# A change to a kernel

A Trainium2 kernel in raw Bass. Each change is traced through the code before it is run; then its result is given, and at the end why.

## The inputs

From the reference program:

~~~python
D_MODEL = 1024
BATCH = 1
SEQ = 512
DEPTH = 1
HEAD_DIM = 64
SCALE = HEAD_DIM ** -0.5
EPS = 1e-6
NEG = -1e30
DIL_PAIRS = ((128, 1), (512, 4), (2048, 16))
N_DIL_GROUPS = len(DIL_PAIRS)
HEADS_A = 8
WIDTH_A = N_DIL_GROUPS * HEADS_A * HEAD_DIM
OUT_A = HEADS_A * HEAD_DIM
ROT_DIM_A = HEAD_DIM // 4
THETA_PARTIAL = 500000.0
HEADS_B_Q = 8
HEADS_B_KV = 2
WIDTH_B_Q = HEADS_B_Q * HEAD_DIM
WIDTH_B_KV = HEADS_B_KV * HEAD_DIM
OUT_B = WIDTH_B_Q
Q_BLOCK = 128
GRID_W = 64
THETA_AXIAL = 10000.0
N_BRANCHES = 2
IN_COLS = 3 * WIDTH_A + WIDTH_B_Q + 2 * WIDTH_B_KV + N_BRANCHES * D_MODEL
N_EXPERTS = 32
TOP_K = 4
D_FF = 1024
SWIGLU_LIMIT = 7.0
SWIGLU_ALPHA = 1.702
EXPERT_BLOCK = 128
DEPTH_2 = 2
CHUNK = 64
NEG_INF = -1e30
N_BRANCH = 3
BR_WIDTH = 512
SGU_BLOCK = 128
SGU_GROUPS = 8
SGU_GROUP_DIM = BR_WIDTH // SGU_GROUPS
MLA_HEADS = 8
MLA_NOPE = 64
MLA_ROPE = 32
MLA_V = 64
MLA_QK = MLA_NOPE + MLA_ROPE
MLA_Q_RANK = 256
MLA_KV_RANK = 128
ROPE_BASE = 10000.0
def setup_inputs(seed=0):
    out = dict(first_inputs(seed))
    for name, value in second_inputs(seed + 1).items():
        if name != "x":
            out[name + "_2"] = value
    return out
def setup_inputs(seed=0):
    import zlib
    import numpy as np
    out = dict(_drawn_inputs(seed))
    spreads = {}
    factors = {'b_gate': 6.055,
     'kn_a': 4.745,
     'qn_b': 3.036,
     'b_gate_up': 3.193,
     'b_down': 3.562,
     'sgu_ln_b_2': 5.314,
     'mla_q_norm_g_2': 5.081,
     'mla_kv_norm_g_2': 3.425}
    for name, (base, spread) in spreads.items():
        noise = np.random.default_rng([zlib.crc32(name.encode()), seed]).standard_normal(out[name].shape)
        drawn = base * np.exp(spread * noise) if base else spread * noise
        out[name] = __import__('jax').numpy.asarray(drawn.astype(out[name].dtype))
    for name, factor in factors.items():
        out[name] = (out[name] * factor).astype(out[name].dtype)
    return out
~~~

## The kernel

This version passes the check below. Parts that the changes do not touch are left out, as marked.

~~~python
from contextlib import ExitStack
import numpy as np
import concourse.bass as bass
from concourse import mybir
P = 128
S = 512
TT = S // P
D = 1024
E = 64
EPS = 1e-6
NEG = -1e30
ATT_SCALE = E ** -0.5
DILATIONS = ((128, 1), (512, 4), (2048, 16))
GRID_W = 64
NE, TOPK = 32, 4
LIMIT, ALPHA = 7.0, 1.702
BS = 96
LPE = -(-S // BS)
# ... lines 19 to 86 left out
def build(nc, A, out):
    ctx = ExitStack()
    with ctx:
        consts = constant_parts()
        AR = ctx.enter_context(nc.sbuf_tensor("arena", [P, 53200], F32))
# ... lines 92 to 96 left out
        X, HT, W, CON = 0, 4096, 8192, 12288
# ... lines 98 to 128 left out
        names = ("ident_in x0_in x1_in x2_in x3_in x_nat x_done post_in gains_in const_in mask_in grow_in norm_sq norm_ms norm_sd norm_h tr tr_free "
# ... lines 130 to 132 left out
                 "h2_out logit_mm top_rdy top_exp sel_rdy pos_mm addr_rdy listed gathered gmat_rdy table_rdy "
                 "slot_in ch0 ch1 ch2 ch3 ch4 ch5 ch_free xt xt_free gu_rdy gu_out act_g sig_g act_rdy rows_out "
                 "y_rdy rsc_rdy tok_rdy scattered all_out bdown_in comb0 comb1 comb2 comb3 gt_rdy x_out "
# ... lines 136 to 145 left out
        SEM = {n: ctx.enter_context(nc.semaphore(n)) for n in names}
        BASE = 16
        FROM_ZERO = set("gates_out share_in near_out near_in warm gain_mm cleared fill_w ident_in mla_in x0_in x1_in x2_in x3_in x_nat post_in gains_in const_in mask_in grow_in w0_in w1_in wb0_in wb1_in h2_out gb_in gathered slot_in ch0 ch1 ch2 "
# ... lines 149 to 157 left out
        def apart(eng, count):
            if not isinstance(count, int):
                eng.sem_inc(SEM["seen"])
        V, AC, G, PE = nc.vector, nc.scalar, nc.gpsimd, nc.tensor
# ... lines 162 to 245 left out
        def dense_pe(pe, c, k, lhsT, kt, ncols, before=None, moving=None, early=None):
# ... lines 247 to 275 left out
        class Quarters:
# ... lines 277 to 349 left out
            def act(self, act, c, k, f, i, n=512, across=False):
                T, F, w = c.of("T") + k, c.of("F") + f, 256 if across else n // 2
                bank, after, read = ((0, 1, 3), (2, 3, 1), (0, 4, 2), (0, 6, 0))[i]
                act.wait_ge(SEM["part_mm"], up(7 * F + after))
                act.wait_ge(SEM["ev"], up(4 * T - read))
                AC.activation(v(self.parts[i], 2 * w), PS[:, bank, 0:2 * w], ACT.Copy).then_inc(SEM["part_out"], 1)
            def dve(self, dve, c, k, f, i, dst, n=512, across=False):
# ... lines 357 to 363 left out
                bank, after, put = ((1, 2, 1), (2, 5, 3), (None, 6, 4), (3, 7, 4))[i]
                dve.wait_ge(SEM["part_mm"], up(7 * F + after))
# ... lines 366 to 368 left out
            def gated(self, dve, c, i, gates, merged, begun):
                F = c.of("F")
                row, col = ((0, 0), (0, 1), (1, 1), (1, 0))[i]
                bank, after, put = ((1, 2, 1), (2, 5, 3), (None, 6, 4), (3, 7, 4))[i]
                other, to = ((None, 0), (None, 2), (3, 1), (None, 3))[i]
                g, m = (a[:, 2 * row:2 * row + 2, 256 * col:256 * col + 256] for a in (gates, merged))
                dve.wait_ge(SEM["part_mm"], up(7 * F + after))
# ... lines 376 to 1162 left out
        R = SC
# ... lines 1164 to 1172 left out
        ALLR, ALLT, TOK = W + 2640, W + 2640 + LPE * NE, W + 2600
# ... lines 1174 to 1184 left out
        def gather(pool, n):
            pool.wait_ge(SEM["tok_rdy"], up(n))
            apart(pool, n)
            G.indirect_dma_start(out=v(XG, D), out_offset=None, in_=H2D,
                                 in_offset=bass.IndirectOffsetOnAxis(ap=v(TOK, 1).bitcast(U32), axis=0),
                                 bounds_check=S - 1, oob_is_err=False).then_inc(SEM["gathered"], 16)
# ... lines 1191 to 1209 left out
        def router_stage():
# ... lines 1211 to 1247 left out
            def dve_(dve, c):
# ... lines 1249 to 1309 left out
                def rows_of_lists(first, n):
                    nobody, found_, rows_, tokens = (v(o + first, n) for o in (R + 1856, TAB + 1024, ALLR, ALLT))
# ... lines 1312 to 1321 left out
                V.tensor_copy(v(TOK, 1).bitcast(I32), v(ALLT, 1).bitcast(I32)).then_inc(SEM["tok_rdy"], 1)
# ... lines 1323 to 1412 left out
        RSC, BCUR = W + 2561, W + 2564
# ... lines 1414 to 1420 left out
        def expert_stage():
# ... lines 1422 to 1424 left out
            rsc, tok = (v(o, 1).bitcast(I32) for o in (RSC, TOK))
            def column(at, col):
                return AR[:, bass.ds(col + at, 1)].bitcast(I32)
# ... lines 1428 to 1433 left out
            def sp_(sp, c):
# ... lines 1435 to 1452 left out
                sp.wait_ge(SEM["gathered"], 16 * final + 32)
                apart(sp, 16 * final + 32)
            def pe_(pe, c):
# ... lines 1456 to 1459 left out
                def gather_T(n, free=0):
                    pe.wait_ge(SEM["gathered"], 16 * n)
# ... lines 1462 to 1569 left out
                    pe.wait_ge(SEM[f"comb{tt}"], 16)
                    for n in range(2):
                        for k in (2, 3):
                            PE.matmul(PS[:, SUMS[tt] + n], v(DIAG + P * (2 * tt + k - 6), P), v(BIG + 4096 * tt + D * k + 512 * n, 512),
                                      start=(k == 2), stop=False)
                last_rows(0, True)
                last_rows(1, True)
                for tt in (2, 3):
                    two_rows(tt)
                    last_rows(tt, False)
            def act_(act, c):
                act.wait_ge(SEM["first_rdy"], up(1))
                final = last_block(act)
                def copy_T(n):
                    act.wait_ge(SEM["xt"], up(n))
                    apart(act, n)
                    AC.activation(v(XT, D), PS[:, 4:6].rearrange("p a b -> p (a b)"), ACT.Copy).then_inc(SEM["xt_free"], 1)
                copy_T(1)
                act.wait_ge(SEM["gt_mm"], up(1))
                AC.activation(v(GT, S, NE), PS[0:NE, 6], ACT.Copy)
                AC.activation(v(SEL, S, NE, BS), PS[BS:P, 7], ACT.Copy).then_inc(SEM["gt_rdy"], 1)
                with act.Fori(0, final + 1) as j:
                    few = entry(act, FEW, j, 1)
                    def gate(h):
                        act.wait_ge(SEM["act_g"], up(2 * j + h + 1))
                        apart(act, 2 * j + h + 1)
                        AC.activation(v(SG_, 512), v(GS_, 512), ACT.Sigmoid, scale=ALPHA).then_inc(SEM["sig_g"], 1)
                    def rows_ready():
                        act.wait_ge(SEM["ch_free"], up(12 * j + 24))
                        apart(act, 12 * j + 24)
                        act.wait_ge(SEM["rows_out"], up(j))
                        apart(act, j)
                    def rows_of_block(more):
                        for h in range(2):
                            act.wait_ge(SEM["ch_free"], up(12 * j + 16 + 4 * h))
                            apart(act, 12 * j + 16 + 4 * h)
                            last = AC.activation(v(GU_ + 512 * h, 512), PS[:, 4 + h], ACT.Copy)
                            if more:
                                last = AC.activation(v(GV_ + 256 * h, 256), PS[:, 3 - h, 0:256], ACT.Copy)
                            last.then_inc(SEM["gu_out"], 1)
                            gate(h)
                        copy_T(j + 2)
                        rows_ready()
                        AC.activation(v(Y_, 512, HB), PS[0:HB, 6], ACT.Copy)
                        last = AC.activation(v(Y_ + 512, 512, HB), PS[HB:P, 7], ACT.Copy)
                        if more:
                            for g in range(4):
                                last = AC.activation(v(Y_ + 256 * g, 256, QB, HB), PS[QB * g:QB * (g + 1), 7 - g // 2, 0:256], ACT.Copy)
                        last.then_inc(SEM["y_rdy"], 1)
                    with act.If(few > 0):
                        rows_of_block(False)
                    with act.Else():
                        rows_of_block(True)
                    act.wait_ge(SEM["table_rdy"], up(1))
                AC.activation(v(SM + 320, 1), ident[:, 0:1], ACT.Sqrt)
            def dve_(dve, c):
                final = last_block(dve)
                dve.wait_ge(SEM["gathered"], 16)
                V.tensor_copy(tok, column(ALLT, entry(dve, BCOL, 1, LISTS - 1))).then_inc(SEM["tok_rdy"], 1)
                def last_gates():
                    here_last = entry(dve, BCOL, final, LISTS - 1)
                    V.tensor_copy(v(TOKF, 1, BS), column(ALLT, here_last)[0:BS])
                    V.drain()
                    for tt in range(TT):
                        V.tensor_scalar(v(TOKF + 1 + tt, 1, BS), v(TOKF, 1, BS), float(PART), float(-P * PART * tt), ALU.mult, ALU.add)
                    V.drain()
                    dve.wait_ge(SEM["share_in"], 16)
                    for tt in range(TT):
                        last = V.scalar_tensor_tensor(v(SEL + P * tt, P, BS), v(CO["iota_p"], P, BS), v(TOKF + 1 + tt, 1, BS),
                                                      v(SEL + P * tt, P, BS), ALU.is_equal, ALU.mult)
                    last.then_inc(SEM["sel_made"], 1)
                    for i in range(4):
                        V.tensor_scalar(v(DIAG + P * i, P), ident, v(GATES + 8 + 4 * (i // 2) + 2 + i % 2, 1), None, ALU.mult)
                    V.drain().then_inc(SEM["diag_rdy"], 1)
                def block(j, ends):
                    e = entry(dve, BE, j, NE - 1)
                    V.tensor_copy(v(BCUR, 16), dyn(BT + e * 16, 16))
                    if ends:
                        V.drain()
                        last_gates()
# ... lines 1650 to 1660 stand in the diff
                        dve.wait_ge(SEM["gu_rdy"], up(2 * j + h + 1))
                        apart(dve, 2 * j + h + 1)
                        V.tensor_tensor(g, PS[:, 2 * h].rearrange("p (f t) -> p f t", f=4), bias(0), ALU.add)
                        V.drain()
                        V.tensor_scalar(g, g, LIMIT, None, ALU.min).then_inc(SEM["act_g"], 1)
                        V.tensor_tensor(u, PS[:, 2 * h + 1].rearrange("p (f t) -> p f t", f=4), bias(8), ALU.add)
                        V.drain()
                        V.tensor_scalar(u, u, LIMIT, -LIMIT, ALU.min, ALU.max)
                        V.drain()
                        V.scalar_tensor_tensor(v(US_, 512), v(US_, 512), 1.0, v(GS_, 512), ALU.add, ALU.mult)
                        V.drain()
                        dve.wait_ge(SEM["sig_g"], up(2 * j + h + 1))
                        apart(dve, 2 * j + h + 1)
                        V.tensor_tensor(v(AT_ + 512 * h, 512), v(US_, 512), v(SG_, 512), ALU.mult)
                        V.drain().then_inc(SEM["act_rdy"], 1)
                    if not ends:
                        dve.wait_ge(SEM["rows_out"], up(j))
                        apart(dve, j)
                        V.tensor_copy(rsc, column(ALLR, here)).then_inc(SEM["rsc_rdy"], 1)
                with dve.Fori(0, final) as j:
                    block(j, False)
                block(final, True)
            def pool_(pool, c):
                pool.wait_ge(SEM["first_rdy"], up(1))
                G.memset(v(Y_, D, BS), 0.0)
                G.drain()
                final = last_block(pool)
                def next_rows(n):
                    pool.wait_ge(SEM["xt"], up(n - 1))
                    apart(pool, n - 1)
                    gather(pool, n)
                def scatter(n):
                    pool.wait_ge(SEM["y_rdy"], up(n))
                    apart(pool, n)
                    pool.wait_ge(SEM["rsc_rdy"], up(n))
                    apart(pool, n)
                    G.indirect_dma_start(out=YD, out_offset=bass.IndirectOffsetOnAxis(ap=rsc.bitcast(U32), axis=0),
                                         in_=y, in_offset=None,
                                         bounds_check=S * TOPK - 1, oob_is_err=False).then_inc(SEM["scattered"], 16)
                def scatter_over(n):
                    pool.wait_ge(SEM["scattered"], 16 * n)
                    apart(pool, 16 * n)
                    pool.sem_inc(SEM["rows_out"])
                next_rows(2)
                pool.wait_ge(SEM["gt_rdy"], up(1))
                pool.dma_start(GATES_T, v(GT, S, NE)).then_inc(SEM["gates_out"], 16)
                next_rows(3)
                e_last = entry(pool, BE, final, NE - 1)
                pool.wait_ge(SEM["gates_out"], 16)
                pool.dma_start(v(SEL, S, BS), GATES_T[bass.ds(e_last, 1)].rearrange("o t -> (o t)").partition_broadcast(BS)).then_inc(SEM["share_in"], 16)
                pool.wait_ge(SEM["cleared"], 16)
                scatter(1)
                with pool.Fori(1, final) as j:
                    next_rows(j + 3)
                    scatter_over(j)
                    scatter(j + 1)
                scatter_over(final)
                pool.sem_inc(SEM["all_out"])
                pool.wait_ge(SEM["gathered"], final * 16 + 32)
                apart(pool, final * 16 + 32)
            return Stage({}, sp=sp_, pe=pe_, act=act_, dve=dve_, pool=pool_, fenced=False)
        def combine_stage():
            def dve_(dve, c):
                for tt in range(TT):
                    dve.wait_ge(SEM[f"comb{tt}"], 16)
                    weighted_rows(tt, range(4 if tt < 2 else 2))
                    dve.wait_ge(SEM["comb_mm"], up(tt + 1))
                    last = V.tensor_tensor(x3[:, tt], x3[:, tt], PS[:, SUMS[tt]:SUMS[tt] + 2].rearrange("p a b -> p (a b)"), ALU.add)
                    last.then_inc(SEM["x_done"], 1)
                    if tt:
                        norm_pre.mean(dve, c, tt - 1)
                        norm_pre.scale(dve, c, tt - 1)
                norm_pre.mean(dve, c, TT - 1)
                norm_pre.scale(dve, c, TT - 1)
            def act_(act, c):
                for tt in range(TT):
                    norm_pre.square(act, c, tt)
                    norm_pre.root(act, c, tt)
                    if tt:
                        norm_pre.copy(act, c, tt - 1)
# ... lines 1741 to 2367 left out
~~~

## The check

Each version is built for the chip and then run in the instruction-level simulator with its race detector on. The run must end, and the outputs must be finite and agree with the reference within bounds. A version can fail by a data race, a semaphore race, a deadlock, NaN or inf, wrong values, a read of memory that it has not written, or a refusal by the build. The simulator fills memory that was never written with NaN and refuses most reads of bytes that still belong to an earlier tile.

## Change 1, to the kernel above

~~~diff
--- before.py
+++ after.py
@@ -1650,11 +1650,15 @@
                     else:
                         here = entry(dve, BCOL, j, LISTS - 1)
                         after = entry(dve, BCOL, j + 2, LISTS - 1)
-                        dve.wait_ge(SEM["gathered"], 16 * j + 32)
-                        apart(dve, 16 * j + 32)
-                        V.tensor_copy(tok, column(ALLT, after))
-                        V.drain().then_inc(SEM["tok_rdy"], 1)
+                        def tokens_after():
+                            dve.wait_ge(SEM["gathered"], 16 * j + 32)
+                            apart(dve, 16 * j + 32)
+                            V.tensor_copy(tok, column(ALLT, after))
+                            V.drain().then_inc(SEM["tok_rdy"], 1)
+                        V.drain()
                     for h in range(2):
+                        if h and not ends:
+                            tokens_after()
                         g, u, s_ = v2(GS_, 4, P), v2(US_, 4, P), v2(SG_, 4, P)
                         def bias(o):
                             return v(BCUR + o + 4 * h, 4).unsqueeze(2).to_broadcast([P, 4, P])
~~~

### Trace

1. Hunk inventory, one hunk in `block(j, ends)`, non-final branch.
 - The wait on `gathered` (16j+32), its `apart`, the copy `tok <- column(ALLT, after)` and the drain that increments `tok_rdy` move into a local function `tokens_after`.
 - A plain `V.drain()` takes their place before the h loop.
 - `tokens_after()` is called at the start of trip h=1 when `ends` is false. No shape, bank, index or buffer address alters.

2. Does the new `V.drain()` keep BCUR safe? `V.tensor_copy(v(BCUR, 16), dyn(BT + e * 16, 16))` writes the biases, and `bias(0)` and `bias(8)` read them. Formerly the `tok_rdy` drain stood between them. The Trainium skill warns that a same-engine Vector read after write can be stale with nothing between. The added drain separates the pair, so this closes.

3. How many `tok_rdy` increments are there? The router posts 1, the expert prologue posts 2 after `gathered` 16, and block j posts j+3. Blocks 0 to final-1 run `range(2)` with h=1 once each, so each still posts one. `block(final, True)` has `ends` true and skips the call. The total is final+2. Pool asks for `next_rows(2)`, `next_rows(3)`, then j+3 for j from 1 to final-1, the last being final+2. Counts agree.

4. Can the later increment close a cycle at block 0? DVE h=0 waits `gu_rdy` 1 and `sig_g` 1. ACT posts `sig_g` 1 in `gate(0)` after `act_g` 1, before any `rows_ready`. DVE then waits `gathered` 32, which is gather 2. It needs `xt` 1 and `tok_rdy` 2, both from before this point. Block 0 posts `tok_rdy` 3, and pool's `next_rows(3)` goes on. `gates_out`, `share_in` and `scatter(1)` follow that gather in pool, but DVE asks `share_in` only in `last_gates`. ACT's block-0 `rows_ready` asks `rows_out` 0. No cycle appears.

5. Middle trip, j=3. Pool iteration 3 sits in `next_rows(6)` until block 3 reaches h=1; only then does `scatter_over(3)` raise `rows_out` to 3. Does anything ahead of h=1 in block 3 need `rows_out` 3? DVE's own `rows_out` wait stands after the h loop. ACT's is in `rows_ready`, after both gates and `copy_T(5)`. ACT's `sig_g` 7 needs block 2's `rows_ready`, that is `rows_out` 2, given in pool iteration 2 after `next_rows(5)`, whose `tok_rdy` 5 came from block 2's h=1. Gather 5 is what DVE awaits with `gathered` 80, and it needs only that same `tok_rdy` 5 and `xt` 4. The chain descends in j.

6. Could PE need gather j+3 inside block j? The PE loop is left out. ACT's `copy_T(j + 2)` pairs with transpose j+2, and the final total, 16·final+32, makes j+2 the largest at j=final. With that pairing block j needs gather j+2, enabled by block j-1.

7. Last trips: block final-1 posts `tok_rdy` final+2 at h=1, so pool's last `next_rows` ends, then `scatter_over(final-1)` and `scatter(final)`. The `rsc_rdy` copy still follows the h loop. It closes.

8. Is TOK overwritten while a gather reads its offsets? The copy still follows `gathered` 16j+32. Gather j+3 cannot be issued before `tok_rdy` j+3, so no other DMA can fill the count; the full increment means gather j+2 has ended. The skill's caution on two DMAs sharing one semaphore is therefore met. The drain carries the increment, so pool sees a finished TOK.

9. Did the early `gathered` wait protect h=0's writes of GS_, US_ or AT_? It orders DVE after pool's gather j+2, hence after `xt` j+1, a PE event feeding block j+1 minus one, that is block j's input. `gu_rdy` 2j+1 comes from PE matmuls on that same input, so the h=0 wait covers the PE side. ACT's reading of US_ or SG_ is not ordered by gathering; `act_g` and `sig_g` order it.

10. Are `after` and `here` still valid at h=1? `here` already lives past the h loop to the `rsc` copy. No printed line between rewrites `after`; the body of `entry` is left out. The copy's neighbours are the `act_rdy` drain before and its own drain after. Operands are the same SBUF columns, legal for VectorE.

11. Weighing: no fault is found. The riskiest new place is pool stalled at `next_rows(j+3)` while rows wait on `scatter_over(j)`. It closes because `dve.wait_ge(SEM["rows_out"], up(j))` and ACT's `rows_ready()` come after the point that posts `tok_rdy`. Unseen PE and SP lines leave a small doubt. The forecast is a pass.

Verdict before the run: it passes the check (chance of passing: 89 in 100).

### Result

The version passed the check. It also gave the right result on a Trainium2 chip.

## Why change 1 passed

A near version failed with a data race:

~~~text
RaceCondition: Single-core race (core 0)
READ(arena) without proper synchronization with prior op WRITE(arena) which is DVE instruction #962, but this READ is only synchronized with DVE instructions through #960.
Prior Instruction I-13217 : DVE TensorCopy out=[dt.float32@arena_set+10756:[[53200, 128], [1, 16]]] in=[dt.float32@arena_set:R[DVE_tmp_13224][[53200, 128], [1, 16]]] 
Current Instruction I-13262 : DVE TensorTensor out=[dt.float32@arena_set+9216:[[53200, 128], [1, 512]]] in=[dt.float32@banks_set:[[4096, 128], [1, 512]], dt.float32@arena_set+10756:[[53200, 128], [1, 4], [0, 128]]] op=AluOpType.add 
~~~

From that version to this one:

~~~diff
--- before.py
+++ after.py
@@ -1656,4 +1656,5 @@
                             V.tensor_copy(tok, column(ALLT, after))
                             V.drain().then_inc(SEM["tok_rdy"], 1)
+                        V.drain()
                     for h in range(2):
                         if h and not ends:
~~~

The easiest place to break is the bias table. Each block starts with `V.tensor_copy(v(BCUR, 16), dyn(BT + e * 16, 16))`, and trip h=0 reads it through `bias(0)`. In the kernel before the change the only drain between them on this path was `V.drain().then_inc(SEM["tok_rdy"], 1)`. Change 1 moves that drain to h=1, and its new `V.drain()` keeps the pair ordered.

The near version differs only by lacking that line. Its message names the pair: I-13217, a DVE TensorCopy writing arena+10756 (`BCUR`, 8192 + 2564), and I-13262, a DVE TensorTensor reading 10756 as 4 values broadcast over 128, which has the shape of `bias(0)` at h=0. That read was synchronized only through #960, while the write is #962. The rule is the checker's, and the Trainium skill's Vector page agrees: a same-engine read after write without a wait can be stale.

The moved request also holds. Block j still posts `tok_rdy` j+3 before DVE's and ACT's `rows_out` j waits, so pool can leave `next_rows(j + 3)` and reach `scatter_over(j)`.

The trace in hindsight. The forecast was right. Step 2 decided it; step 11 ranked the pool stall as riskiest, though the near run broke on step 2's pair.

Step 4: "`gates_out`, `share_in` and `scatter(1)` follow that gather in pool": the `gates_out` DMA is issued before `next_rows(3)`; only its wait follows.

Step 5: "it needs only that same `tok_rdy` 5 and `xt` 4": in pool order `scatter_over(1)` and `scatter(2)`, with `y_rdy` 2 and `rsc_rdy` 2, come first. Both come from block 1, so the chain still descends.

Step 9: "ACT's reading of US_ or SG_": the printed sigmoid reads `GS_` and writes `SG_`.

Steps 6, 9 and 10 rested partly on left-out PE lines and the body of `entry`; the pass settles those doubts for the simulated run.

To carry over. When a Vector block that ends in a drain is moved later, check which earlier write that drain also ordered for the reads now left ahead of it, and whether a drain still stands between them. Then check that the moved increment still precedes every wait that depends on it.
